# A change to a kernel

A Trainium2 kernel in raw Bass. Each change is traced through the code before it is run; then its result is given, and at the end why.

## The inputs

From the reference program:

~~~python
D_MODEL = 1024
BATCH = 1
SEQ = 512
DEPTH = 1
DEC_BATCH = 8
DEC_SEQ = 8
PAST_LEN = 2048
PAGE_SIZE = 128
M_HEADS = 4
M_HEAD_DIM = 128
M_WIDTH = M_HEADS * M_HEAD_DIM
M_CHUNK = 64
CONV_WIDTH = 4
QK_WIDTH = 2 * M_WIDTH
A_HEADS = 4
A_HEAD_DIM = 128
A_GROUP_WIDTH = A_HEADS * A_HEAD_DIM
WINDOWS = (128, 512, 2048)
DILATIONS = (1, 4, 16)
N_GROUPS = 3
A_OUT_WIDTH = A_GROUP_WIDTH
IN_SPLITS = (QK_WIDTH, M_WIDTH, M_WIDTH, M_HEADS, M_HEADS) + (A_GROUP_WIDTH,) * (3 * N_GROUPS) + (D_MODEL, D_MODEL)
D_IN = sum(IN_SPLITS)
P_HEADS = 8
P_QDIM = 256
P_HALF = P_QDIM // 2
P_NKEYS = 128
P_EXPERTS = P_NKEYS * P_NKEYS
P_TOPK = 16
P_TOKEN_BLOCK = 256
RMS_EPS = 1e-6
kernel_name = 'hybrid_mlstm_dilated_attn_peer_step'
~~~

The reference program's inputs, by name, type and shape:

~~~text
x_prompt: float32 [1, 512, 1024]
x_sample: float32 [8, 8, 1024]
cache_win0_kv: float32 [1, 8, 128, 2, 4, 128]
cache_win1_kv: float32 [1, 8, 512, 2, 4, 128]
cache_win2_kv: float32 [1, 8, 2048, 2, 4, 128]
state_mlstm_C: float32 [1, 8, 4, 128, 128]
state_mlstm_n: float32 [1, 8, 4, 128]
state_mlstm_m: float32 [1, 8, 4]
state_conv: float32 [1, 8, 3, 1024]
c_prompt: float32 [1, 1024]
c_sample: float32 [8, 1024]
w_ada: float32 [1, 1024, 6144]
b_ada: float32 [1, 6144]
g_pre1: float32 [1, 1024]
g_post1: float32 [1, 1024]
g_pre2: float32 [1, 1024]
g_post2: float32 [1, 1024]
w_in: float32 [1, 1024, 8712]
conv_w: float32 [1, 4, 1024]
conv_b: float32 [1, 1024]
b_igate: float32 [1, 4]
b_fgate: float32 [1, 4]
mh_norm_g: float32 [1, 512]
w_a: float32 [1, 512, 1024]
w_b: float32 [1, 512, 1024]
w_out: float32 [1, 1024, 1024]
peer_wq: float32 [1, 1024, 2048]
peer_k1: float32 [1, 128, 128]
peer_k2: float32 [1, 128, 128]
peer_u: float32 [1, 16384, 1024]
peer_v: float32 [1, 16384, 1024]
~~~

## The kernel

This version passes the check below. Parts that the changes do not touch are left out, as marked.

~~~python
from contextlib import ExitStack
import numpy as np
import concourse.bass as bass
from concourse import mybir
F32 = mybir.dt.float32
U32 = mybir.dt.uint32
ALU = mybir.AluOpType
ACT = mybir.ActivationFunctionType
AX = mybir.AxisListType.X
P = 128
D = 1024
KD = D // P
SEQ = 512
PT = SEQ // P
NS, LS = 8, 8
TS = NS * LS
T = SEQ + TS
TH = T // 2
H = 4
G = 3
WINDOWS = (128, 512, 2048)
DILATIONS = (1, 4, 16)
RES = (1, 4, 8)
CW = 4
PH = 8
TOPK = 16
NKEYS = 128
SLOTS = PH * TOPK
EPS = 1e-6
SCALE = float(P) ** -0.5
# ... lines 31 to 36 stand in the diff
    return P if i < PT else TS
def heads_of(i):
    return PH if i < PT else PH // 2
def tile_cols(i):
    return slice(i * P, i * P + tile_rows(i))
# ... lines 42 to 46 left out
def constants():
# ... lines 48 to 55 left out
    for q in range(2):
        own = q * 4 + (row // LS) % 4
        at = row % LS
# ... lines 59 to 86 left out
def broadcast_mid(ap, n, at):
    dims = [list(x) for x in ap.ap]
    return bass.AP(ap.tensor, ap.offset, dims[:at] + [[0, n]] + dims[at:])
# ... lines 90 to 95 left out
def roll_pieces(d):
    out = []
    for g in range(G):
        w, n = WINDOWS[g], max(1, WINDOWS[g] // 256)
        size = (w - LS) * D // n
        for s in range(NS):
            for c in range(n):
                at = c * size
# ... lines 104 to 106 left out
class Chain:
    def __init__(self, eng, sem):
        self.eng, self.sem, self.n = eng, sem, 0
    def step(self, ins):
        self.n += 1
        ins.then_inc(self.sem, 1)
        self.eng.wait_ge(self.sem, self.n)
def modulated_input(nc, k, d, n, held):
# ... lines 115 to 117 left out
    with ExitStack() as ctx:
        sb = lambda n, s, dt=F32: ctx.enter_context(nc.sbuf_tensor(n, s, dt))
# ... lines 120 to 126 left out
        ms = sb("ada_ms", [P, NCH])
        rt = sb("ada_rt", [P, NCH])
        ready = [k.sem(f"ada_w_ready{r}") for r in range(len(ORDER))]
        s_c, s_pad, s_silu, s_mm, s_part, s_fold, s_mod, s_chain, s_ident, s_const, s_x, s_sq, s_ms, s_rt, s_xn, s_tr, s_ev, s_in, s_shift = (
            k.sem("ada_" + name) for name in ("c", "pad", "silu", "mm", "part", "fold", "mod", "chain", "ident", "const", "x",
                                              "sq", "ms", "rt", "xn", "turned", "taken", "input", "shift"))
        ps = k.ps
# ... lines 134 to 262 left out
class LateModulation:
    CHUNKS = 4 * D // CHUNK
    FIRST = 2 * D // CHUNK
    SLOTS = 1
    BANK = 7
    def __init__(self, nc, k, d, ctx):
        sb = lambda n, s: ctx.enter_context(nc.sbuf_tensor(n, s, F32, side="right"))
# ... lines 270 to 272 left out
        self.rows = sb("late_rows", [P, D])
        self.ready = [k.sem(f"late_w_ready{r}") for r in range(self.SLOTS)]
        self.s_mm, self.s_in, self.s_taken, self.s_rows, self.s_out = (
            k.sem("late_" + n) for n in ("mm", "in", "taken", "rows", "out"))
# ... lines 277 to 296 left out
        rows, gain = self.rows, self.gain
# ... lines 298 to 308 left out
    def store(self, sp):
        sp.wait_ge(self.s_rows, 3)
        for j in range(4):
            dst = self.d["rows"].rearrange("n a (w j x) -> n (a w) j x", w=2, j=4)[:, :, j, :]
            sp.dma_start(dst, self.rows[32 * j:32 * j + NC, :].rearrange("n (w x) -> n w x", x=P)).then_inc(self.s_out, 16)
        sp.wait_ge(self.s_out, 64)
def weight_ring(nc, k, name, ctx, slots, side=None):
    ring = Shared()
    ring.w = ctx.enter_context(nc.sbuf_tensor(name + "_ring", [P, slots, KD, CHUNK], F32, side=side))
# ... lines 318 to 320 left out
def project(nc, k, name, rhsT, jobs, early=None, late=None, masks=None, samples=None):
    units = []
    for n, (kind, _, _) in enumerate(jobs):
# ... lines 324 to 327 left out
    with ExitStack() as ctx:
        held = early or weight_ring(nc, k, name, ctx, NR)
        wring, ready, slots = held.w, held.ready, held.slots
        s_mm, s_ev, s_half, s_whole = (k.sem(f"{name}_{n}") for n in ("mm", "taken", "half", "whole"))
        folded = [u for u, (n, j) in enumerate(units) if jobs[n][0] == "token" and j == PT]
        ps = k.ps
        with nc.Block() as block:
            @block.gpsimd
            def _(pool):
                for u in range(len(units)):
                    if k.rolls:
                        pool.wait_ge(s_mm, u + 1)
                        dst, src = k.rolls.pop()
# ... lines 341 to 358 left out
            def _(pe):
                for u, (n, j) in enumerate(units):
# ... lines 361 to 373 left out
                    for c in range(KD):
                        on = dict(start=c == 0, stop=c == KD - 1)
# ... lines 376 to 420 left out
        def take(act, j, r, res, g=g):
# ... lines 422 to 424 left out
class Masks:
    def __init__(self, nc, k, d, ctx):
        self.d = d
        self.tile = ctx.enter_context(nc.sbuf_tensor("pa_masks", [P, G, SEQ], F32))
        self.loaded = k.sem("pa_masks")
# ... lines 430 to 433 left out
class MlstmProjections:
    SLOTS = 2
    BANK = 6
    WIDE = CHUNK // 2
    def __init__(self, nc, k, d, m, ctx):
        self.k, self.m = k, m
        self.ring = ctx.enter_context(nc.sbuf_tensor("mp_ring", [P, self.SLOTS, KD, self.WIDE], F32))
        self.ready = [k.sem(f"mp_w_ready{r}") for r in range(self.SLOTS)]
        self.s_mm, self.s_taken = k.sem("mp_mm"), k.sem("mp_taken")
        self.weights = d["w_mlstm"]
        self.loads = 6
        self.pieces, self.last = [], []
# ... lines 446 to 449 left out
    def load(self, sp, loads):
        for n in loads:
            if n >= self.SLOTS:
                sp.wait_ge(self.s_mm, self.last[n - self.SLOTS])
            sp.dma_start(self.ring[:, n % self.SLOTS], self.weights[n]).then_inc(self.ready[n % self.SLOTS], 16)
    def product(self, pe, count):
        for u in range(self.done_pe, self.done_pe + count):
# ... lines 457 to 461 left out
            w, hT, bank = self.ring[:, n % self.SLOTS], self.k.hT, self.BANK + u % 2
            for c in range(KD):
                on = dict(start=c == 0, stop=c == KD - 1)
# ... lines 465 to 471 left out
    def take(self, act, count):
        m = self.m
        for u in range(self.done_act, self.done_act + count):
            n, j = self.pieces[u]
            res = self.k.ps[:, self.BANK + u % 2, :]
            act.wait_ge(self.s_mm, u + 1)
            if n < 4:
                b = 2 * n + j // 2
                if j % 2 == 0:
                    ins = act.activation(m.raw[:, b, CW - 1:CW - 1 + TH], res[:, 0:TH], ACT.Copy)
                else:
                    act.activation(m.raw[:, b, CW - 1 + TH:CW - 1 + SEQ], res[:, 0:SEQ - TH], ACT.Copy)
# ... lines 484 to 491 stand in the diff
    steps = [(i, h) for i in range(PT) for h in range(H)]
    N = len(steps)
    with ExitStack() as ctx:
        sb = lambda n, s, dt=F32: ctx.enter_context(nc.sbuf_tensor(n, s, dt))
# ... lines 496 to 499 left out
        den = sb("pa_den", [P, N])
        rden = sb("pa_rden", [P, N])
        s_s, s_max, s_exp, s_norm, s_t, s_te, s_pv, s_o, s_chain, s_kv = (
            k.sem("pa_" + n) for n in ("scores", "max", "exp", "norm", "turned", "turned_taken", "pv",
                                       "out", "chain", "kv"))
        ps = k.ps
# ... lines 506 to 509 left out
        with nc.Block() as block:
            @block.sync
            def _(sp):
                mp.load(sp, range(mp.SLOTS))
                for g in range(G):
                    mp.load(sp, range(mp.SLOTS + g, mp.SLOTS + g + 1))
                    sp.dma_start(d["kT_p"][g], a.qk[:, (2 * g + 1) * H:(2 * g + 2) * H, :]).then_inc(s_kv, 16)
# ... lines 517 to 520 left out
            def _(pool):
                for s in range(N):
                    pool.wait_ge(s_t, s + 1)
                    for _ in range(min(3 if s else 4, len(k.rolls))):
                        dst, src = k.rolls.pop()
                        pool.dma_start(dst, src).then_inc(k.s_roll, 16)
# ... lines 527 to 601 left out
class SampleAttention:
# ... lines 603 to 607 left out
    SR = 3
    QUADS = 2
    AQ = NS // QUADS
    QT = AQ * LS
    OLD, NEW = G * P, G * TS
# ... lines 613 to 616 left out
        sb = lambda n, s: ctx.enter_context(nc.sbuf_tensor(n, s, F32))
# ... lines 618 to 625 left out
        self.mx, self.nb, self.den, self.rden = (sb("sa_" + n, [P, self.QUADS]) for n in ("mx", "nb", "den", "rden"))
# ... lines 627 to 633 left out
    def load(self, sp, jobs):
        d, ring = self.d, self.ring
        for n in jobs:
# ... lines 637 to 643 left out
            else:
                for g in sorted({g for g, _ in units}):
                    mine = [(u, r) for u, (g_, r) in enumerate(units) if g_ == g]
                    at, first, many = mine[0][0], mine[0][1], len(mine)
                    dst = ring[:, n % self.SR, at * H * P:(at + many) * H * P].rearrange("p (r n) -> p r n", r=many)
# ... lines 649 to 653 left out
    def places(self, n, g):
        QT = self.QT
        o = [u[0] for u in self.ALL].index(g) * H * QT + QT - LS
        step = H * QT + 1
# ... lines 658 to 680 left out
    def zeros(self, pe, bank, first, n):
        for h in range(H):
            pe.matmul(self.k.ps[h * self.QT:(h + 1) * self.QT, bank, first:first + n], self.spread[:, 0, self.NW * self.QT:],
                      self.k.hT[:, 0, 0:n], start=True, stop=False, skip_group_check=True)
# ... lines 685 to 697 left out
    def product(self, pe, n):
        ps, QT = self.k.ps, self.QT
# ... lines 700 to 703 left out
        for part, units in enumerate(self.UNITS):
# ... lines 705 to 707 left out
            for u, (g, r) in enumerate(units):
                last = s % self.AQ == self.AQ - 1 and r == RES[g] - 1 and (v == 0 or g == G - 1)
                for h in range(H):
                    rows = slice(h * QT, (h + 1) * QT)
                    o = ps[rows, self.OUT, q * P:(q + 1) * P] if v else ps[rows, self.SCORES + q, g * P:(g + 1) * P]
                    at = (w + 1) * QT - (s % self.AQ + 1) * LS
# ... lines 714 to 719 left out
        smask, ps, sc, OLD, NEW = self.smask, self.k.ps, self.sc, self.OLD, self.NEW
# ... lines 721 to 740 left out
    def turn(self, pe):
        OLD, sc, ident = self.OLD, self.sc, self.k.ident
# ... lines 743 to 748 left out
    def take_new(self, act):
        ps, pN = self.k.ps, self.pN
# ... lines 751 to 753 left out
        act.activation(self.pT[:].rearrange("p a n -> p (a n)"),
                       ps[:, self.TURNED:self.TURNED + 2, :].rearrange("p b n -> p (b n)")[:, 0:self.QUADS * G * P],
                       ACT.Copy).then_inc(self.s_taken, 1)
# ... lines 757 to 766 left out
    def take_sums(self, act):
        act.wait_ge(self.s_used, 2 * NS * self.PARTS)
        act.activation(self.sc[:, 0, 0:self.QUADS * P], self.k.ps[:, self.OUT, 0:self.QUADS * P],
                       ACT.Copy).then_inc(self.s_taken, 1)
# ... lines 771 to 783 left out
    def store_new(self, sp):
        k, d = self.k, self.d
        for g in range(G):
            sp.dma_start(d["kT_s"][g], k.qkS[:, (2 * g + 1) * H:(2 * g + 2) * H, :]).then_inc(self.s_out, 16)
        sp.dma_start(d["v_s"], k.vS[0:TS]).then_inc(self.s_out, 16)
    def stored(self, sp):
        sp.wait_ge(self.s_out, 16 * (G + 1))
A_, W_, E_, X_ = range(4)
GATES = ((1, 0), (1, 1), (0, 0), (0, 1))
CG_LOADS = NS * SampleAttention.PARTS
def conv_and_gates(nc, k, d, m, sa):
    RAWS = NS * (CW - 1 + LS)
    with ExitStack() as ctx:
        sb = lambda n, s, dt=F32: ctx.enter_context(nc.sbuf_tensor(n, s, dt))
# ... lines 798 to 804 left out
        carry = sb("cg_carry", [H, T])
        restart = sb("cg_restart", [H, T])
        ig, fg, lf, e, bb = (placed(nc, "cg_" + n, [H, T], k.keep + 4 * T * j)
                             for j, n in enumerate(("ig", "fg", "lf", "e", "b")))
        mt = carry
        WIDE = CHUNK // 2
        ow = placed(nc, "cg_ow", [P, KD, WIDE], k.keep + 4 * T * 5)
        s_wg, ow_ready, s_om, s_ot = k.sem("cg_wg_ready"), k.sem("cg_ow_ready"), k.sem("cg_o_mm"), k.sem("cg_o_taken")
        mprev = sb("cg_mprev", [H, PT + NS])
        mlast = sb("cg_mlast", [H, PT + NS])
# ... lines 815 to 822 stand in the diff
            @block.sync
            def _(sp):
                sp.dma_start(wg[:], d["w_gates"]).then_inc(s_wg, 16)
                for dst, src in ((state[:], "stateT"), (cw[:], "conv_w"), (gb[:], "b_gates")):
                    sp.dma_start(dst, d[src]).then_inc(s_in, 16)
                sp.dma_start(ow[:], d["w_mlstm"][6]).then_inc(ow_ready, 16)
                for dst, src in ((m0[:], "m0"), (carry[:], "c_carry"), (restart[:], "c_restart")):
                    sp.dma_start(dst, d[src]).then_inc(s_in, 16)
                sa.load(sp, range(sa.SR))
                for dst, src in ((m.tri[:], "c_tri"), (m.stri[:], "c_stri"), (m.mhg[:], "mh_norm_g")):
                    sp.dma_start(dst, d[src]).then_inc(m.s_const, 16)
# ... lines 834 to 838 left out
                sp.dma_start(d["conv_p"], newp[:]).then_inc(s_out, 16)
                sp.dma_start(d["conv_s"], news[:]).then_inc(s_out, 16)
                sa.load(sp, range(4 * sa.PARTS, 6 * sa.PARTS))
                sp.wait_ge(s_mn, 2)
                sp.dma_start(d["m_new"], m.new[:]).then_inc(m.s_new, 16)
                sa.load(sp, range(6 * sa.PARTS, CG_LOADS))
                sp.wait_ge(s_out, 32)
# ... lines 846 to 852 stand in the diff
                ins.then_inc(s_sc, 1)
                pool.wait_ge(s_sc, 1)
            @block.tensor
            def _(pe):
# ... lines 857 to 875 left out
                for n in range(4):
                    sa.product(pe, n)
# ... lines 878 to 889 stand in the diff
                mm.then_inc(s_tr, 1)
                for n in range(5, NS - 1):
# ... lines 892 to 896 left out
            def _(act):
                chain = Chain(act, s_one)
                act.wait_ge(s_gm, 1)
                act.wait_ge(s_in, 6 * 16)
# ... lines 901 to 906 left out
                def output_gates(us):
                    for u in us:
# ... lines 909 to 911 left out
                        act.activation(m.o[0:r, j, o:o + WIDE], ps[0:r, 1 + u % 3, 0:WIDE], ACT.Copy).then_inc(s_ot, 1)
# ... lines 913 to 916 left out
                gate_rows(0, ig).then_inc(s_f, 1)
                def silu(b):
                    act.wait_ge(s_cv, b + 1)
                    act.activation(m.qk[:, b, :], m.qk[:, b, :], ACT.Silu).then_inc(s_silu, 1)
# ... lines 921 to 925 left out
                silu(2)
                silu(3)
# ... lines 928 to 934 stand in the diff
                output_gates(range(6, 7))
                silu(5)
# ... lines 937 to 941 left out
            def _(dve):
# ... lines 943 to 945 left out
                dve.wait_ge(s_in, 6 * 16)
# ... lines 947 to 969 left out
                def gate_rows():
# ... lines 971 to 975 left out
                    first = lambda t: t[:, SEQ:T].rearrange("h (s l) -> h s l", s=NS)[:, :, 0]
                    dve.tensor_copy(e[:], ig[:])
                    chain.step(dve.tensor_tensor(mprev[:, PT:], first(lf), m0[:], ALU.add))
                    chain.step(dve.tensor_tensor(first(e), first(e), mprev[:, PT:], ALU.max))
                    chain.step(dve.tensor_tensor(fg[:], lf[:], restart[:], ALU.add))
                    chain.step(dve.tensor_tensor_scan(mt[:], fg[:], e[:], 0.0, ALU.add, ALU.max))
                    mtp, mts = rows(mt)
                    bp, bs = rows(bb)
# ... lines 984 to 987 left out
                    chain.step(dve.tensor_tensor(m.M[:], mt[:], bb[:], ALU.subtract))
# ... lines 989 to 1003 stand in the diff
                convolution(0)
# ... lines 1005 to 1023 left out
class Merge:
# ... lines 1025 to 1028 left out
    def __init__(self, nc, k, d, o, ctx):
        self.k, self.d, self.o = k, d, o
        self.sig = ctx.enter_context(nc.sbuf_tensor("mg_sig", [P, 2, GROUPED], F32))
        self.s_gate, self.s_branch, self.s_sig, self.s_taken, self.s_add = (
            k.sem("mg_" + n) for n in ("gate", "branch", "sigmoid", "taken", "add"))
# ... lines 1034 to 1061 left out
    def take(self, dve, t):
# ... lines 1063 to 1065 left out
        dst = merged[:, b, :] if t < KD else sig
        dve.tensor_tensor(dst, self.k.ps[:, self.BRANCH, self.COLS], sig, ALU.mult).then_inc(self.s_taken, 1)
# ... lines 1068 to 1070 left out
def mlstm_and_merge(nc, k, d, m, sa, o):
    LAST = NCH - 1
    before_sums = lambda c: 2 * c - 1
    after_sums = lambda c: 2 * c
# ... lines 1075 to 1084 stand in the diff
        kw = sb("ml_kw", [P, H, P])
        iw = sb("ml_iw", [P, H, P])
        hn = sb("ml_hn", [P, H, P])
        dn = sb("ml_dn", [P, H])
        rd = sb("ml_rd", [P, H])
        ss = sb("ml_ss", [P, H])
        ms = sb("ml_ms", [P, H])
        rt = sb("ml_rt", [P, H])
        qm = placed(nc, "ml_qm", [P, H, NS * (TS + LS)], m.at_rows)
        vm = placed(nc, "ml_vm", [TS, H, NS, P], m.at_qk)
        mg = Merge(nc, k, d, o, ctx)
        s_in, s_pre, s_e, s_w, s_s, s_mid, s_iw, s_h1, s_ms, s_rt, s_hn, s_tr, s_tt, s_c, s_vm, s_su, s_sc, s_dec, s_z, s_qm, s_out, s_chain = (
            k.sem("ml_" + n) for n in ("in", "pre", "expo", "w", "s", "mid", "inter", "sum", "ms", "root", "h", "turned",
                                       "turned_taken", "state", "vmask", "seq_update", "seq_state", "decayed", "zero",
                                       "qmask", "out", "chain"))
# ... lines 1100 to 1110 stand in the diff
                mg.load(sp, 1)
                cache(NS)
# ... lines 1113 to 1121 left out
                sp.wait_ge(sa.s_used, 2 * NS * sa.PARTS)
                for n in range(2):
# ... lines 1124 to 1147 stand in the diff
                ins.then_inc(s_qm, 1)
# ... lines 1149 to 1162 stand in the diff
                    r, cols = tile_rows(c), tile_cols(c)
                    if c >= 1:
                        pe.wait_ge(s_c, c)
                        pe.wait_ge(s_iw, c)
                        pe.wait_ge(s_h1, c)
                    for h in range(H):
                        o = h * P
                        pe.transpose(ps[0:r, 0, o:o + P], m.qk[:, H + h, cols], k.ident[:])
                        pe.matmul(ps[0:r, 1, o:o + r], k.sel[:, o:o + r], m.M[:, cols], start=True, stop=True)
                        mm = pe.matmul(ps[0:r, 2, o:o + r], m.qk[:, H + h, cols], m.qk[:, h, cols],
                                       start=True, stop=True)
                    mm.then_inc(s_pre, 1)
                def sums(c):
# ... lines 1176 to 1206 stand in the diff
                    pe.wait_ge(s_hn, c + 1)
                    if c >= 1:
                        pe.wait_ge(s_tt, c)
                    for h in range(H):
                        mm = pe.transpose(ps[:, 4, h * P:h * P + r], hn[0:r, h, :], k.ident[0:r, 0:r])
                    mm.then_inc(s_tr, 1)
                def update(h):
                    if h >= 2:
                        pe.wait_ge(s_sc, h)
                    vh = vm[:, h].rearrange("p s n -> p (s n)")
                    for half in range(2):
                        mm = pe.matmul(ps[:, UPDATE[h][half], :], kw[0:TS, h, :], vh[:, half * CHUNK:(half + 1) * CHUNK],
# ... lines 1219 to 1240 left out
                pe.wait_ge(s_h1, NCH)
# ... lines 1242 to 1255 left out
            def _(act):
# ... lines 1257 to 1259 left out
                for c in range(NCH):
                    r, cols = tile_rows(c), tile_cols(c)
                    act.wait_ge(s_e, c + 1)
                    for h in range(H):
                        ins = act.activation(w[0:r, h, 0:r], w[0:r, h, 0:r], ACT.Exp, bias=m.cols[0:r, c, A_, h:h + 1])
# ... lines 1265 to 1268 left out
                        mg.sigmoid(act, before_sums(c))
                    if c == LAST:
# ... lines 1271 to 1277 stand in the diff
                    if c == LAST:
                        sa.take_out(act)
                        mg.sigmoid(act, TAIL)
                    act.wait_ge(s_ms, c + 1)
                    act.activation(rt[0:r], ms[0:r], ACT.Sqrt).then_inc(s_rt, 1)
                    act.wait_ge(s_tr, c + 1)
                    act.wait_ge(m.s_const, 48)
                    for h in range(H):
                        ins = act.activation(k.hmT[:, h, cols], ps[:, 4, h * P:h * P + r], ACT.Copy,
# ... lines 1287 to 1291 left out
            def _(dve):
# ... lines 1293 to 1296 left out
                for c in range(NCH):
# ... lines 1298 to 1300 left out
                    dve.tensor_tensor(w[0:r, :, 0:r], broadcast_mid(mask, H, 1), by_head(1, r)[:, :, 0:r],
                                      ALU.subtract).then_inc(s_e, 1)
                    for h in range(H):
                        dve.tensor_scalar(kw[0:r, h, :], by_head(0, r)[:, h, :], m.cols[0:r, c, X_, h:h + 1], None,
                                          ALU.mult)
                    dve.wait_ge(s_w, c + 1)
                    dve.tensor_tensor(sT[0:r, :, 0:r], w[0:r, :, 0:r], by_head(2, r)[:, :, 0:r],
# ... lines 1308 to 1311 left out
                    elif c < LAST:
                        sa.lay(dve, NS + 2 * c)
# ... lines 1314 to 1335 stand in the diff
                    for h in range(H):
                        ins = dve.scalar_tensor_tensor(hn[0:r, h, :], hn[0:r, h, :], rd[0:r, h:h + 1],
                                                       m.o[0:r, c, h * P:(h + 1) * P], ALU.mult, ALU.mult)
                    chain.step(ins)
                    for h in range(H):
                        ins = dve.tensor_tensor_reduce(iw[0:r, h, :], hn[0:r, h, :], hn[0:r, h, :], 1.0, 0.0, ALU.mult,
                                                       ALU.add, ss[0:r, h:h + 1])
                    chain.step(ins)
                    dve.tensor_scalar(ms[0:r], ss[0:r], 1.0 / P, EPS, ALU.mult, ALU.add).then_inc(s_ms, 1)
                    mg.take(dve, after_sums(c))
                    if c == LAST:
                        mg.take(dve, TAIL)
                    dve.wait_ge(s_rt, c + 1)
                    chain.step(dve.reciprocal(rd[0:r], rt[0:r]))
# ... lines 1350 to 1364 stand in the diff
                    mg.take(dve, TAIL + 1 + h)
                for t in range(TAIL + 1 + H, mg.UNITS):
                    mg.take(dve, t)
GROUP = 2
GROUPED = GROUP * P
REST = T - GROUPED
# ... lines 1371 to 1374 left out
QUERY_BANK, SCORE_BANK, SUM_BANK, SIDE_BANK = 0, 1, 2, 6
# ... lines 1376 to 1393 left out
    u, step = divmod(g - SIDE_FIRST, 3)
    return (u + SIDE_EARLY, step) if 0 <= u < 2 * KD - SIDE_EARLY and step < 2 else None
def side_product(g):
    b, step = divmod(g - SIDE_FIRST - 3 * (2 * KD - SIDE_EARLY), 2)
    return b if 0 <= b < KD and step == 0 else None
def side_tile(g):
    i, step = divmod(g - SIDE_FIRST - 3 * (2 * KD - SIDE_EARLY) - 2 * KD, 14)
    return (i + GROUP, step) if 0 <= i < NCH - GROUP else None
RING = 10
BATCH = 2
# ... lines 1404 to 1407 left out
WIDE = RING + 2
# ... lines 1409 to 1415 left out
def output_and_experts(nc, k, d, e, front):
    with ExitStack() as ctx:
        sb = lambda n, s, dt=F32: ctx.enter_context(nc.sbuf_tensor(n, s, dt))
        ring, gate2, fy = e.ring, e.gf[:, 0:2], e.gf[:, 2]
        ss = sb("op_ss", [P, 2, NCH, 2])
        ms = sb("op_ms", [P, 2, NCH])
        rt = sb("op_rt", [P, 2, NCH])
        rs = sb("op_rs", [P, 2, NCH])
        s_mm, s_sq, s_ms, s_rt, s_y1, s_x1, s_h2, s_tr, s_tt = (
            k.sem("op_" + n) for n in ("mm", "square", "ms", "root", "taken", "x1", "h2", "turned", "turned_taken"))
# ... lines 1426 to 1453 left out
        arrived = [k.sem(f"pr_row{r}") for r in range(WIDE)]
        s_keys, s_in, s_q, s_qt, s_sc, s_sct, s_nt, s_ex, s_idx, s_dot, s_gel, s_dg, s_v, s_cf, s_fsq, s_fms, s_frt, s_ft, s_y, s_out, s_chain, s_act = (
            k.sem("pr_" + n) for n in ("keys", "in", "query", "query_taken", "scores", "scores_taken", "top", "exp",
# ... lines 1457 to 1461 left out
        ps = k.ps
# ... lines 1463 to 1470 left out
        with nc.Block() as block:
# ... lines 1472 to 1547 left out
            def _(pe):
                def query(r, piece):
                    cols = query_span(r, piece)
# ... lines 1551 to 1808 left out
            def _(dve):
# ... lines 1810 to 1860 left out
                def finish(i):
                    r, kind, bank = tile_rows(i), int(i == PT), SUM_BANK + 2 * (i % GROUP)
# ... lines 1863 to 1879 left out
                def trunk_of(i):
                    r, rows, bank = tile_rows(i), front.rows_s if i == PT else front.rows_p, 2 * i if i < GROUP else SIDE_BANK
# ... lines 1882 to 1884 left out
                    for n in range(2):
                        cols = slice(n * CHUNK, (n + 1) * CHUNK)
# ... lines 1887 to 1896 left out
                def input_of(i):
                    r, rows = tile_rows(i), front.rows_s if i == PT else front.rows_p
# ... lines 1899 to 1904 left out
                def rest_merged(u):
                    dst = side_sig[1] if u % 2 else front.rest[:, u // 2, :]
                    dve.wait_ge(s_sig, u + 1)
                    dve.wait_ge(s_branch, u + 1)
                    dve.tensor_tensor(dst, ps[:, SIDE_BANK + 1, 0:REST], side_sig[u % 2], ALU.mult).then_inc(s_taken, 1)
# ... lines 1910 to 1956 left out
def build(nc, d):
    with ExitStack() as ctx:
        sb = lambda n, s, dt=F32, c=ctx: c.enter_context(nc.sbuf_tensor(n, s, dt))
# ... lines 1960 to 1965 left out
        k.sem = early_sem
        k.ps = ctx.enter_context(nc.psum_tensor("ps", [P, 8, 512], F32))
        k.ident = sb("ident", [P, P])
# ... lines 1969 to 1979 left out
        with ExitStack() as att, ExitStack() as beside:
# ... lines 1981 to 1988 left out
            with ExitStack() as pa:
                a = Shared()
                a.qk = sb("a_qk", [P, 2 * G * H, SEQ], F32, pa)
# ... lines 1992 to 1997 left out
                o.unit = ctx.enter_context(nc.sbuf_tensor("side_unit", [P, 2, KD + H, P], F32, side="right"))
                o.merged = ctx.enter_context(nc.sbuf_tensor("merged", [P, KD, GROUPED], F32, side="right"))
# ... lines 2000 to 2006 stand in the diff
            nc.clear_and_free_semaphores(k.early)
            nc.all_engine_barrier()
            k.sem = lambda n: ctx.enter_context(nc.semaphore(n))
# ... lines 2010 to 2012 left out
            o.s_w = [k.sem(f"op_w{n}") for n in range(2)]
            o.unit_ready = [k.sem(f"side_unit_ready{u}") for u in range(2)]
            ls = lambda n, s: att.enter_context(nc.sbuf_tensor(n, s, F32))
# ... lines 2016 to 2023 stand in the diff
            conv_and_gates(nc, k, d, m, sa)
            raws.close()
# ... lines 2026 to 2031 left out
        e.wq_ready = k.sem("pr_wq_ready")
        e.first = trunk[:, 0:4, 0:GROUPED]
# ... lines 2034 to 2041 left out
        o.s_xr = [k.sem(f"op_x{i}") for i in range(GROUP, NCH)]
        o.s_r, o.s_x, o.s_rs = k.sem("op_rows"), k.sem("op_x"), k.sem("op_sample_rows")
        output_and_experts(nc, k, d, e, o)
def kernel(**inputs):
# ... lines 2046 to 2048 left out
    W = H * P
    w_in = a["w_in"][0]
    at = np.cumsum([0, 2 * W, W, W, H, H] + [W] * (3 * G) + [D, D]).tolist()
# ... lines 2052 to 2060 left out
    ins = {
# ... lines 2062 to 2070 left out
        "b_gates": np.tile(np.concatenate([np.stack([a["b_igate"][0], a["b_fgate"][0]], 1),
                                           np.zeros((32 - H, 2), np.float32)]), (4, 1)),
        "w_merge": np.stack([np.concatenate([by_row(part(14 + br)[:, o:o + P]), by_row(a[name][0][:, o:o + P])], 1)
                             for o in range(0, D, P) for br, name in enumerate(("w_a", "w_b"))]),
# ... lines 2075 to 2081 stand in the diff
        "peer_wq": chunks(a["peer_wq"][0], 2 * P),
        "keysT": np.stack([a["peer_k1"][0].T, a["peer_k2"][0].T], 1),
        "uv": np.concatenate([a["peer_u"][0], a["peer_v"][0]], 1),
# ... lines 2085 to 2091 left out
    ins["kcacheA"] = np.concatenate(kc[:2], 2)
    ins["kcacheB"] = kc[2]
    ins.update(constants())
# ... lines 2095 to 2101 stand in the diff
    nc = bacc.Bacc("TRN2", target_bir_lowering=False, num_devices=1)
    d = {n: nc.dram_tensor("in_" + n, x.shape, mybir.dt.from_np(x.dtype), kind="ExternalInput").ap()
         for n, x in ins.items()}
    d.update({n: nc.dram_tensor("out_" + n, s, F32, kind="ExternalOutput").ap() for n, s in outs.items()})
    d["rows"] = nc.dram_tensor("rows", (NC, 4, D), F32, kind="Internal").ap()
    build(nc, d)
    res = run_bass_kernel_spmd(nc, [{"in_" + n: x for n, x in ins.items()}], core_ids=[0]).results[0]
    r = {n: np.asarray(res["out_" + n]).reshape(s) for n, s in outs.items()}
    win_p, win_s = [], []
    for g in range(G):
# ... lines 2112 to 2114 left out
        win_p.append(np.stack([keys, vals], 1)[SEQ - keep:][None, None])
        nk = r["kT_s"][g].transpose(2, 1, 0).reshape(NS, LS, H, P)
# ... lines 2117 to 2125 stand in the diff
~~~

## The check

Each version is built for the chip and then run in the instruction-level simulator with its race detector on. The run must end, and the outputs must be finite and agree with the reference within bounds. A version can fail by a data race, a semaphore race, a deadlock, NaN or inf, wrong values, a read of memory that it has not written, or a refusal by the build. The simulator fills memory that was never written with NaN and refuses most reads of bytes that still belong to an earlier tile.

## Change 1, to the kernel above

~~~diff
--- before.py
+++ after.py
@@ -31,6 +31,8 @@
 NEG = -1e30
 NC = NS + 1
 CHUNK = 512
+WITH = P + 1
+STEP = P + 2
 NR = 3
 NCH = PT + 1
 def tile_rows(i):
@@ -484,8 +486,9 @@
                     out = m.rawS[:, b].rearrange("p (s l) -> p s l", s=NS)[:, :, CW - 1:CW - 1 + LS]
                     ins = act.activation(out, res[:, SEQ - TH:TH].rearrange("p (s l) -> p s l", s=NS), ACT.Copy)
             else:
-                r, o = tile_rows(j), n % 2 * self.WIDE
-                ins = act.activation(m.v[0:r, j, o:o + self.WIDE], res[0:r, 0:self.WIDE], ACT.Copy)
+                r, first = tile_rows(j), n % 2 * H // 2
+                ins = act.activation(m.v[0:r, j, first:first + H // 2, 0:P],
+                                     res[0:r, 0:self.WIDE].rearrange("p (h n) -> p h n", n=P), ACT.Copy)
             ins.then_inc(self.s_taken, 1)
         self.done_act += count
 def prompt_attention(nc, k, d, a, m):
@@ -815,8 +818,10 @@
         s_in, s_st, s_gm, s_gt, s_lf, s_f, s_cv, s_silu, s_rows, s_exp, s_tr, s_chain, s_out, s_new, s_mn, s_sc = (
             k.sem("cg_" + n) for n in ("in", "state", "gate_mm", "gate_taken", "logf", "f_abs", "conv", "silu", "rows",
                                        "exp", "turned", "chain", "out", "new", "mnew", "kscale"))
-        s_one = k.sem("cg_act")
+        s_one, s_zero = k.sem("cg_act"), k.sem("cg_rows_zero")
         ps = k.ps
+        def row_of(kind):
+            return m.rows[32 * kind:32 * kind + H]
         def rows(t):
             return t[:, 0:SEQ].rearrange("h (c t) -> h c t", c=PT), t[:, SEQ:T].rearrange("h (s l) -> h s l", s=NS)
         with nc.Block() as block:
@@ -846,7 +851,8 @@
             @block.gpsimd
             def _(pool):
                 sa.zero(pool)
-                pool.memset(m.ones[:], 1.0)
+                pool.memset(m.rows, 0.0).then_inc(s_zero, 1)
+                pool.memset(m.v[:, :, :, P:WITH], 1.0)
                 pool.wait_ge(s_silu, 2 * H)
                 for b in range(H, 2 * H):
                     ins = pool.tensor_scalar(m.qk[:, b, :], m.qk[:, b, :], SCALE, None, ALU.mult)
@@ -878,12 +884,10 @@
                     output_gate(n + 2)
                 sa.product(pe, 4)
                 pe.wait_ge(s_exp, 1)
+                kinds = k.ident[:].rearrange("p (a x) -> p a x", x=32)[:, :, 0:H]
                 for c in range(NCH):
                     r = tile_rows(c)
-                    for kind in range(4):
-                        o = (c * 4 + kind) * H
-                        mm = pe.matmul(ps[0:r, 4, o:o + H], m.rows[:, kind, tile_cols(c)], k.ident[0:H, 0:H],
-                                       start=True, stop=True)
+                    pe.matmul(ps[0:r, 4, c * 4 * H:(c + 1) * 4 * H], m.rows[:, tile_cols(c)], kinds, start=True, stop=True)
                 for h in range(H):
                     mm = pe.matmul(ps[:, 0, h * (PT + NS):(h + 1) * (PT + NS)], k.sel[:, h * P:(h + 1) * P],
                                    m.decay[:], start=True, stop=True)
@@ -928,7 +932,7 @@
                 output_gates(range(4, 5))
                 act.wait_ge(s_rows, 1)
                 for kind in (W_, E_, X_):
-                    act.activation(m.rows[:, kind, :], m.rows[:, kind, :], ACT.Exp)
+                    act.activation(row_of(kind), row_of(kind), ACT.Exp)
                 act.activation(m.decay[:], m.decay[:], ACT.Exp).then_inc(s_exp, 1)
                 output_gates(range(5, 6))
                 silu(4)
@@ -989,15 +993,16 @@
                     Mp, Ms = rows(m.M)
                     dve.tensor_copy(mlast[:, 0:PT], Mp[:, :, P - 1])
                     dve.tensor_copy(mlast[:, PT:], Ms[:, :, LS - 1])
-                    chain.step(dve.tensor_tensor(m.rows[:, A_, :], ig[:], bb[:], ALU.subtract))
-                    chain.step(dve.tensor_scalar(m.rows[:, E_, :], mt[:], -1.0, None, ALU.mult))
+                    dve.wait_ge(s_zero, 1)
+                    chain.step(dve.tensor_tensor(row_of(A_), ig[:], bb[:], ALU.subtract))
+                    chain.step(dve.tensor_scalar(row_of(E_), mt[:], -1.0, None, ALU.mult))
                     for kind, sign in ((W_, 0), (X_, 1)):
-                        outp, outs = rows(m.rows[:, kind, :])
+                        outp, outs = rows(row_of(kind))
                         if kind == W_:
                             dve.tensor_tensor(outp, broadcast_mid(mprev[:, 0:PT], P, 2), Mp, ALU.subtract)
                             dve.tensor_tensor(outs, broadcast_mid(mprev[:, PT:], LS, 2), Ms, ALU.subtract)
                         else:
-                            ap_, as_ = rows(m.rows[:, A_, :])
+                            ap_, as_ = rows(row_of(A_))
                             dve.tensor_tensor(outp, ap_, broadcast_mid(mlast[:, 0:PT], P, 2), ALU.subtract)
                             dve.tensor_tensor(outs, as_, broadcast_mid(mlast[:, PT:], LS, 2), ALU.subtract)
                     dve.tensor_tensor(m.decay[:], mprev[:], mlast[:], ALU.subtract).then_inc(s_rows, 1)
@@ -1075,10 +1080,8 @@
     TAIL = 2 * LAST + 1
     with ExitStack() as ctx:
         sb = lambda n, s, dt=F32: ctx.enter_context(nc.sbuf_tensor(n, s, dt))
-        C = sb("ml_C", [P, H, P])
-        n_ = sb("ml_n", [P, H])
-        C0 = sb("ml_C0", [P, NS, H, P])
-        n0 = sb("ml_n0", [P, NS, H])
+        C = sb("ml_C", [P, H, STEP])
+        C0 = sb("ml_C0", [P, NS, H, STEP])
         tri, stri, mhg = m.tri, m.stri, m.mhg
         w = sb("ml_w", [P, H, P])
         sT = sb("ml_sT", [P, H, P])
@@ -1100,11 +1103,16 @@
         ps = k.ps
         UPDATE = ((1, 2), (3, 7), (1, 2), (3, 7))
         by_head = lambda bank, r: ps[0:r, bank, :].rearrange("p (h t) -> p h t", h=H)
+        INTRA, INTER, NEXT = 1, 2, 3
+        def summed(bank, h, r):
+            at = (bank, h * STEP) if h < H - 1 else (0, (bank - INTRA) * STEP)
+            return ps[0:r, at[0], at[1]:at[1] + WITH]
+        def early_heads(bank, r):
+            return ps[0:r, bank, 0:(H - 1) * STEP].rearrange("p (h n) -> p h n", n=STEP)
         with nc.Block() as block:
             @block.sync
             def _(sp):
                 sp.dma_start(C0[:], d["C0"]).then_inc(s_in, 16)
-                sp.dma_start(n0[:], d["n0"]).then_inc(s_in, 16)
                 def cache(n):
                     sa.load(sp, range(n * sa.PARTS, (n + 1) * sa.PARTS))
                 mg.load(sp, 0)
@@ -1124,24 +1132,21 @@
                     sp.dma_start(o.w[:, n], d["w_out"][n]).then_inc(o.s_w[n], 16)
                 sp.wait_ge(s_c, PT)
                 sp.dma_start(d["C_p"], C[:]).then_inc(s_out, 16)
-                sp.dma_start(d["n_p"], n_[:]).then_inc(s_out, 16)
                 sa.store_new(sp)
                 for t in range(TAIL, mg.UNITS - 2):
                     mg.load(sp, t + 2)
                 sp.wait_ge(s_sc, 1 + H)
                 sp.dma_start(d["C_s"], C0[:]).then_inc(s_out, 16)
-                sp.dma_start(d["n_s"], n0[:]).then_inc(s_out, 16)
                 for t in range(mg.UNITS, mg.UNITS + 2):
                     mg.load(sp, t)
-                sp.wait_ge(s_out, 64)
+                sp.wait_ge(s_out, 32)
                 sp.wait_ge(m.s_new, 16)
                 sa.stored(sp)
             @block.gpsimd
             def _(pool):
                 pool.memset(C[:], 0.0).then_inc(s_z, 1)
-                pool.memset(n_[:], 0.0).then_inc(s_z, 1)
                 pool.memset(qm[:], 0.0).then_inc(s_z, 1)
-                pool.wait_ge(s_z, 3)
+                pool.wait_ge(s_z, 2)
                 for h in range(H):
                     out = qm[:, h, :].rearrange("p (s r) -> p s r", r=TS + LS)[:, :, 0:LS]
                     ins = pool.tensor_copy(out, m.qk[:, h, SEQ:T].rearrange("p (s l) -> p s l", s=NS))
@@ -1149,14 +1154,15 @@
                 pool.wait_ge(s_qm, 1)
                 pool.wait_ge(s_pre, NCH)
                 for h in range(H):
-                    pool.tensor_tensor(vm[:, h], broadcast_mid(m.v[0:TS, LAST, h * P:(h + 1) * P], NS, 1),
+                    pool.tensor_tensor(vm[:, h], broadcast_mid(m.v[0:TS, LAST, h, 0:P], NS, 1),
                                        broadcast_mid(k.block[:], P, 2), ALU.mult).then_inc(s_vm, 1)
-                pool.wait_ge(s_in, 32)
+                pool.wait_ge(s_in, 16)
                 pool.wait_ge(s_mid, NCH)
                 dec = m.dcols[:, :, PT:].rearrange("p h s -> p s h")
                 for s in range(NS):
-                    pool.tensor_tensor(C0[:, s], C0[:, s], broadcast_mid(dec[:, s], P, 2), ALU.mult)
-                pool.tensor_tensor(n0[:], n0[:], dec, ALU.mult).then_inc(s_dec, 1)
+                    both = C0[:, s, :, 0:WITH]
+                    ins = pool.tensor_tensor(both, both, broadcast_mid(dec[:, s], WITH, 2), ALU.mult)
+                ins.then_inc(s_dec, 1)
             @block.tensor
             def _(pe):
                 def scores(c):
@@ -1176,31 +1182,20 @@
                     r, cols = tile_rows(c), tile_cols(c)
                     pe.wait_ge(s_s, c + 1)
                     if c == 0:
-                        pe.wait_ge(s_z, 3)
+                        pe.wait_ge(s_z, 2)
                     if c == LAST:
                         pe.wait_ge(s_qm, 1)
-                        pe.wait_ge(s_in, 32)
+                        pe.wait_ge(s_in, 16)
                     for h in range(H):
-                        o = h * P
-                        vh = m.v[0:r, c, o:o + P]
-                        pe.matmul(ps[0:r, 1, o:o + P], sT[0:r, h, 0:r], vh, start=True, stop=True)
-                        pe.matmul(ps[0:r, 0, h:h + 1], sT[0:r, h, 0:r], m.ones[0:r, 0:1], start=True, stop=True)
+                        vh = m.v[0:r, c, h, 0:WITH]
+                        pe.matmul(summed(INTRA, h, r), sT[0:r, h, 0:r], vh, start=True, stop=True)
                         if c < LAST:
-                            pe.matmul(ps[0:r, 2, o:o + P], m.qk[:, h, cols], C[:, h, :], start=True, stop=True)
-                            pe.matmul(ps[0:r, 0, H + h:H + h + 1], m.qk[:, h, cols], n_[:, h:h + 1],
-                                      start=True, stop=True)
-                            pe.matmul(ps[:, 3, o:o + P], kw[0:r, h, :], vh, start=True, stop=True)
-                            mm = pe.matmul(ps[:, 0, 2 * H + h:2 * H + h + 1], kw[0:r, h, :], m.ones[0:r, 0:1],
-                                           start=True, stop=True)
+                            pe.matmul(summed(INTER, h, r), m.qk[:, h, cols], C[:, h, 0:WITH], start=True, stop=True)
+                            mm = pe.matmul(summed(NEXT, h, P), kw[0:r, h, :], vh, start=True, stop=True)
                         else:
                             for s in range(NS):
-                                on = dict(start=s == 0, stop=s == NS - 1)
-                                q = qm[:, h, s * TS:(s + 1) * TS]
-                                pe.matmul(ps[0:r, 2, o:o + P], q, C0[:, s, h, :], **on)
-                            for s in range(NS):
-                                on = dict(start=s == 0, stop=s == NS - 1)
-                                q = qm[:, h, s * TS:(s + 1) * TS]
-                                mm = pe.matmul(ps[0:r, 0, H + h:H + h + 1], q, n0[:, s, h:h + 1], **on)
+                                mm = pe.matmul(summed(INTER, h, r), qm[:, h, s * TS:(s + 1) * TS], C0[:, s, h, 0:WITH],
+                                               start=s == 0, stop=s == NS - 1)
                     mm.then_inc(s_mid, 1)
                 def turn(c):
                     r = tile_rows(c)
@@ -1271,7 +1266,7 @@
                         sa.take_sums(act)
                     act.wait_ge(s_mid, c + 1)
                     for h in range(H):
-                        ins = act.activation(iw[0:r, h, :], by_head(2, r)[:, h, :], ACT.Copy,
+                        ins = act.activation(iw[0:r, h, :], summed(INTER, h, r)[:, 0:P], ACT.Copy,
                                              scale=m.cols[0:r, c, W_, h:h + 1])
                     ins.then_inc(s_iw, 1)
                     mg.sigmoid(act, after_sums(c))
@@ -1314,22 +1309,27 @@
                     if c >= 1:
                         mg.take(dve, before_sums(c))
                     dve.wait_ge(s_mid, c + 1)
-                    chain.step(dve.tensor_tensor(dn[0:r], ps[0:r, 0, H:2 * H], m.cols[0:r, c, W_, :], ALU.mult))
-                    chain.step(dve.tensor_tensor(dn[0:r], ps[0:r, 0, 0:H], dn[0:r], ALU.add))
+                    some, last = slice(0, H - 1), slice(H - 1, H)
+                    dve.tensor_tensor(dn[0:r, some], early_heads(INTER, r)[:, :, P], m.cols[0:r, c, W_, some], ALU.mult)
+                    chain.step(dve.tensor_tensor(dn[0:r, last], summed(INTER, H - 1, r)[:, P:WITH], m.cols[0:r, c, W_, last],
+                                                 ALU.mult))
+                    dve.tensor_tensor(dn[0:r, some], early_heads(INTRA, r)[:, :, P], dn[0:r, some], ALU.add)
+                    chain.step(dve.tensor_tensor(dn[0:r, last], summed(INTRA, H - 1, r)[:, P:WITH], dn[0:r, last], ALU.add))
                     chain.step(dve.scalar_tensor_tensor(dn[0:r], dn[0:r], -1.0, dn[0:r], ALU.mult, ALU.max))
                     chain.step(dve.tensor_tensor(dn[0:r], dn[0:r], m.cols[0:r, c, E_, :], ALU.max))
                     chain.step(dve.reciprocal(rd[0:r], dn[0:r]))
                     if c < LAST:
                         for h in range(H):
                             dc = m.dcols[:, h, c:c + 1]
-                            dve.scalar_tensor_tensor(C[:, h, :], C[:, h, :], dc, ps[:, 3, h * P:(h + 1) * P],
-                                                     ALU.mult, ALU.add)
-                        chain.step(dve.tensor_tensor(n_[:], n_[:], m.dcols[:, :, c], ALU.mult))
-                        dve.tensor_tensor(n_[:], n_[:], ps[:, 0, 2 * H:3 * H], ALU.add).then_inc(s_c, 1)
+                            ins = dve.scalar_tensor_tensor(C[:, h, 0:WITH], C[:, h, 0:WITH], dc, summed(NEXT, h, P),
+                                                           ALU.mult, ALU.add)
+                        ins.then_inc(s_c, 1)
                     dve.wait_ge(s_iw, c + 1)
                     if c >= 1:
                         dve.wait_ge(s_tr, c)
-                    dve.tensor_tensor(hn[0:r], iw[0:r], by_head(1, r), ALU.add).then_inc(s_h1, 1)
+                    dve.tensor_tensor(hn[0:r, some], iw[0:r, some], early_heads(INTRA, r)[:, :, 0:P], ALU.add)
+                    dve.tensor_tensor(hn[0:r, H - 1], iw[0:r, H - 1], summed(INTRA, H - 1, r)[:, 0:P],
+                                      ALU.add).then_inc(s_h1, 1)
                     dve.wait_ge(s_h1, c + 1)
                     if c == 0:
                         dve.wait_ge(m.s_o, 1)
@@ -1350,15 +1350,15 @@
                     dve.tensor_tensor(hn[0:r], hn[0:r], broadcast_mid(rd[0:r], P, 2), ALU.mult).then_inc(s_hn, 1)
                     if 1 <= c < LAST:
                         sa.lay(dve, NS + 2 * c + 1)
-                dve.wait_ge(s_in, 32)
+                dve.wait_ge(s_in, 16)
                 dve.wait_ge(s_dec, 1)
                 dve.wait_ge(s_su, 1)
-                dve.tensor_tensor(n0[:].rearrange("p s h -> p h s"), n0[:].rearrange("p s h -> p h s"),
-                                  ps[:, 0, 0:H * NS].rearrange("p (h s) -> p h s", h=H), ALU.add).then_inc(s_sc, 1)
+                n0 = C0[:, :, :, P].rearrange("p s h -> p h s")
+                dve.tensor_tensor(n0, n0, ps[:, 0, 0:H * NS].rearrange("p (h s) -> p h s", h=H), ALU.add).then_inc(s_sc, 1)
                 for h in range(H):
                     dve.wait_ge(s_su, h + 2)
                     for half in range(2):
-                        dst = C0[:, 4 * half:4 * half + 4, h, :]
+                        dst = C0[:, 4 * half:4 * half + 4, h, 0:P]
                         ins = dve.tensor_tensor(dst, dst, ps[:, UPDATE[h][half], :].rearrange("p (s n) -> p s n", n=P),
                                                 ALU.add)
                     ins.then_inc(s_sc, 1)
@@ -2000,7 +2000,7 @@
                 k.keep = nc.sbuf_top
                 ms = lambda n, s: ml.enter_context(nc.sbuf_tensor(n, s, F32, side="right"))
                 m = Shared()
-                m.v, m.o = ms("m_v", [P, NCH, H * P]), ms("m_o", [P, NCH, H * P])
+                m.v, m.o = ms("m_v", [P, NCH, H, STEP]), ms("m_o", [P, NCH, H * P])
                 rs = lambda n, s: raws.enter_context(nc.sbuf_tensor(n, s, F32, side="right"))
                 m.raw, m.rawS = rs("m_raw", [P, 2 * H, CW - 1 + SEQ]), rs("m_rawS", [P, 2 * H, NS * (CW - 1 + LS)])
                 prompt_attention(nc, k, d, a, m)
@@ -2016,8 +2016,9 @@
             m.at_qk = aligned(nc.sbuf_base)
             m.qk = ls("m_qk", [P, 2 * H, T])
             m.at_rows = aligned(nc.sbuf_base)
-            m.rows, m.M, m.decay = ls("m_rows", [H, 4, T]), ls("m_M", [H, T]), ls("m_decay", [H, PT + NS])
-            m.cols, m.dcols, m.ones = ls("m_cols", [P, NCH, 4, H]), ls("m_dcols", [P, H, PT + NS]), ls("m_ones", [P, 1])
+            m.rows = ls("m_rows", [P, 4, T])[:, 0, :]
+            m.M, m.decay = ls("m_M", [H, T]), ls("m_decay", [H, PT + NS])
+            m.cols, m.dcols = ls("m_cols", [P, NCH, 4, H]), ls("m_dcols", [P, H, PT + NS])
             m.tri, m.stri, m.mhg = ls("m_tri", [P, P]), ls("m_stri", [P, TS]), ls("m_mhg", [P, H])
             m.new = ls("m_new", [H, 1 + NS])
             m.s_const, m.s_new, m.s_o = k.sem("m_const"), k.sem("m_new_out"), k.sem("m_output_gate")
@@ -2075,7 +2076,9 @@
         "conv_w": np.concatenate([a["conv_w"][0], a["conv_b"]]).reshape(CW + 1, 2 * H, P).transpose(2, 1, 0),
         "stateT": a["state_conv"][0].reshape(NS, CW - 1, 2 * H, P).transpose(3, 2, 0, 1),
         "m0": a["state_mlstm_m"][0].T,
-        "C0": a["state_mlstm_C"][0].transpose(2, 0, 1, 3), "n0": a["state_mlstm_n"][0].transpose(2, 0, 1),
+        "C0": np.concatenate([a["state_mlstm_C"][0].transpose(2, 0, 1, 3),
+                              a["state_mlstm_n"][0].transpose(2, 0, 1)[..., None],
+                              np.zeros((P, NS, H, STEP - WITH), np.float32)], 3),
         "mh_norm_g": a["mh_norm_g"][0].reshape(H, P).T,
         "w_out": chunks(a["w_out"][0]),
         "w_out_b": np.stack([by_row(a["w_out"][0][:, o:o + P]) for o in range(0, D, P)]),
@@ -2095,7 +2098,7 @@
     ins = {n: np.ascontiguousarray(x) for n, x in ins.items()}
     outs = {
         "y_p": (SEQ, D), "y_s": (TS, D), "kT_p": (G, P, H, SEQ), "v_p": (G, P, PT, W), "kT_s": (G, P, H, TS),
-        "v_s": (TS, G, W), "C_p": (P, H, P), "n_p": (P, H), "C_s": (P, NS, H, P), "n_s": (P, NS, H),
+        "v_s": (TS, G, W), "C_p": (P, H, STEP), "C_s": (P, NS, H, STEP),
         "m_new": (H, 1 + NS), "conv_p": (P, 2 * H, CW - 1), "conv_s": (P, 2 * H, NS, CW - 1),
         **{f"win{g}_s": (NS, (WINDOWS[g] - LS) * D) for g in range(G)},
     }
@@ -2117,9 +2120,9 @@
         nv = r["v_s"][:, g].reshape(NS, LS, H, P)
         old = r[f"win{g}_s"].reshape(NS, WINDOWS[g] - LS, 2, H, P)
         win_s.append(np.concatenate([old, np.stack([nk, nv], 2)], 1)[None])
-    C_s = r["C_s"].transpose(1, 2, 0, 3)[None]
+    C_s, n_s = r["C_s"][..., 0:P].transpose(1, 2, 0, 3)[None], r["C_s"][..., P].transpose(1, 2, 0)[None]
     return (r["y_p"][None], r["y_s"].reshape(NS, LS, D), *win_p,
-            r["C_p"].transpose(1, 0, 2)[None, None], r["n_p"].T[None, None], r["m_new"][:, 0][None, None],
+            r["C_p"][..., 0:P].transpose(1, 0, 2)[None, None], r["C_p"][..., P].T[None, None], r["m_new"][:, 0][None, None],
             r["conv_p"].transpose(2, 1, 0).reshape(1, 1, CW - 1, 2 * W), *win_s,
-            C_s, r["n_s"].transpose(1, 2, 0)[None], r["m_new"][:, 1:].T[None],
+            C_s, n_s, r["m_new"][:, 1:].T[None],
             r["conv_s"].transpose(2, 3, 1, 0).reshape(1, NS, CW - 1, 2 * W))
~~~

### Trace

1. Hunks in order.
- Constants: `WITH = 129`, `STEP = 130`.
- `take`: `m.v` gains a head axis.
- `conv_and_gates`: adds `s_zero` and `row_of`. Pool zeroes `m.rows` and writes ones to column 128 of `m.v`. One matmul per c goes into bank 4. ACT and DVE use `row_of`.
- `mlstm_and_merge`: `C` and `C0` absorb `n_` and `n0`. `summed` and `early_heads` map banks 0 to 3. Totals become `s_in` 16, `s_z` 2 and `s_out` 32. The decay, denominator, state update and `hn` sum are rewritten.
- `build` and host: `m.v` and `m.rows` reshaped, `m.ones` gone, packed `C0` input, outputs `C_p` and `C_s`.

2. `take`: does `first` land right? n=4 gives `0*4//2 = 0`, and n=5 gives `1*4//2 = 2`. `res[0:r, 0:256]` with n=128 becomes [r,2,128], and the destination `m.v[0:r, j, first:first + 2, 0:P]` is [r,2,128]. For j=4, r is 64. Heads 0,1 and then 2,3 are filled for every j. Column 128 is left for Pool.

3. Who writes column 128 before PE reads it? `pool.memset(m.v[:, :, :, P:WITH], 1.0)` runs in the earlier function's block. Pool then issues the scale ops and waits on `s_sc`. PE reads `m.v[0:r, c, h, 0:WITH]` in the block of `mlstm_and_merge`, after the first block has ended. Writers of columns 0..127 belong to prompt attention. Column 129 is never read: PE stops at 129 columns and `vm` reads `0:P`.

4. `m.rows`: `ls("m_rows", [P, 4, T])[:, 0, :]` is [128,576]. The allocation keeps 4*576*4 = 9216 bytes per partition. `qm` is placed at `m.at_rows` and needs 4*8*72*4 = 9216 bytes, so the reservation matches exactly.

5. Rows used: A_ at 0..3, W_ at 32..35, E_ at 64..67, X_ at 96..99. Are the other 112 rows defined? `pool.memset(m.rows, 0.0).then_inc(s_zero, 1)` covers all 128. DVE issues `dve.wait_ge(s_zero, 1)` before its first row write, so the memset cannot overwrite results. ACT waits on `s_rows`, and PE on `s_exp`; the chain Pool, DVE, ACT, PE orders the zeroed rows too. DVE's X_ op reads `ap_` and `mlast`, both at partition 0, and writes at 96. The inputs share a quadrant, so the Trainium skill's VectorE hang rule for two SBUF inputs in different quadrants does not apply.

6. The merged matmul: `kinds` is ident seen as [128,4,32] and cut to [128,4,4]. Output column 4a+x is the sum over p of rows[p,t]*ident[p,32a+x], which is rows[32a+x,t]. The old column was `(c * 4 + kind) * H + h`; the new range starts at `c*16` with the same inner order. At c=0 it is 0..15, at c=2 32..47, at c=4 64..79 with r=64. Output is written [r,16] against moving [128,4,4]: 16 elements each. No printed line shows whether the builder wants equal ranks. The dropped `mm` is reassigned by the decay loop before `mm.then_inc(s_tr, 1)`.

7. Could zero times infinity arise from joining kinds? Unused rows are zero. Used rows were already contracted against zeros of a 4x4 identity within a kind, so inf in one would already have spoilt its neighbours. A_ is `ig - bb`, and the restart term goes only into `fg` on the printed lines. No new source of NaN appears.

8. PSUM layout. `summed(1,h)` is bank 1 at 0, 130, 260, each 129 wide, ending at 389. `summed(2,·)` and `summed(3,·)` match in banks 2 and 3. Head 3 goes to bank 0 at 0, 130 and 260, ending at 389. All stay under 512.

9. Bank 0 also receives the k transposes. Are they consumed before `sums(0)` writes there? DVE reads `by_head(0, r)` for `kw`, and later issues the `sT` op behind `s_s`; PE waits `s_s >= c+1`. Before scores(1), PE waits `s_c`, `s_iw`, `s_h1` at 1. `s_c` covers NEXT in banks 3 and 0, `s_iw` covers ACT's INTER in banks 2 and 0, and `s_h1` covers INTRA in banks 1 and 0 plus the earlier denominator reads. At c=2 the waits are 2, at c=4 they are 4, and `s_c` reaches 4 from c=0..3. The later updates wait `s_h1` at 5, behind DVE's own `s_iw` wait.

10. Accumulation at c=4: INTER for h runs s=0..7 with start only at 0. For h=3 the INTRA result sits in bank 0 at 0..128, and the INTER start clears bits across bank 0. The Trainium skill (PSUM page) says such a start clears bits and leaves data; INTRA is already complete and no further accumulation targets it. Each INTER group ends before another start hits its bank. This is sound.

11. ACT against DVE after `s_mid`: ACT reads `summed(INTER, h, r)[:, 0:P]` in bank 2 and then bank 0, while DVE reads `early_heads(INTER, r)[:, :, P]` in bank 2 and bank 0. Nothing orders them. Earlier ACT read bank 2 while DVE read bank 0. The Trainium skill's PSUM page says that two engines in one bank and quadrant collide, reads against reads included, so silicon is exposed. Under the stated check the question is whether its detector counts a pair of reads. These leave every byte unchanged, and no printed line shows such a pair being refused. This remains the open risk.

12. Denominator: [r,3] times `m.cols[..., some]`, then head 3, then a chain wait; the two additions repeat that. Covering several ops with the last one's increment relies on in-order VectorE completion; the skill calls its queue strict FIFO. Each op has one PSUM input.

13. State: `C*dc + NEXT` over 129 columns gives n as column 128, since `kw` times ones is the old n sum. `pool.memset(C[:], 0.0)` also defines column 129, which `C_p` stores. DVE writes follow PE's reads through `s_mid`, and the next reads follow `s_c` through scores.

14. Counters: `s_z` has two increments, C and qm, with waits of 2. `s_in` has one DMA, with waits of 16 on PE, Pool and DVE. `s_out` has C_p and C_s, total 32. No printed wait keeps 32 for `s_in` or 64 for `s_out`.

15. Decay: `C0[:, s, :, 0:WITH]` is [128,4,129], and `broadcast_mid(dec[:, s], WITH, 2)` matches. Pool waits `s_mid` 5, so PE has finished C0. The last op carries `s_dec`, and each core works on its own partitions. DVE waits `s_dec` and then adds n in column 128 and C in `0:P`. `C_s` waits `s_sc` 5.

16. Host: C is (P,NS,H,P), n gets a trailing axis and zeros supply one column: 130. Outputs slice `0:P` and index `P`, with transposes matching the old ones. Growth is 160 bytes for `m.v` and roughly 130 for C0 and C net; the total cannot be formed.

17. Weighing: indices, counts and layouts agree. The riskiest new access is the ACT and DVE pair of reads in banks 2 and 0; against PE's writes it is closed by `pe.wait_ge(s_iw, c)` with `pe.wait_ge(s_h1, c)`, but between the two readers only their being reads protects it. The forecast is a pass, with a bank conflict as the main alternative and the rank mismatch in step 6 behind it.

Verdict before the run: it passes the check (chance of passing: 73 in 100).

### Result

The version failed with a data race.

~~~text
PsumBankConflict: PSUM bank conflict (core 0): Activation READ(ps) and the earlier DVE READ(ps) both use PSUM bank 2, partitions 0-31, and nothing orders them: the earlier instruction is DVE instruction #356 and engine Activation is only synchronized with DVE instructions through #349.
Prior Instruction I-4707 : DVE TensorTensor wait:S[ml_mid]>=1 out=[dt.float32@ml_dn_set:[[4, 128], [1, 3]]] in=[dt.float32@ps_set+1152:[[4096, 128], [130, 3]], dt.float32@m_cols_set+4:[[80, 128], [1, 3]]] op=AluOpType.mult 
Current Instruction I-4535 : ACT Activation wait:S[ml_mid]>=1 out=[dt.float32@ml_iw_set:[[512, 128], [1, 128]]] in=[dt.float32@ps_set+1024:[[4096, 128], [1, 128]], 0, dt.float32@m_cols_set+4:[[80, 128], [1, 1]], 0] func=ActivationFunctionType.Copy 
~~~

## Why change 1 failed

Another version passed the same check. Against the failing version (the hunks that bear on the fault; 2 others are left out):

~~~diff
--- before.py
+++ after.py
@@ -1086,8 +1086,8 @@
         w = sb("ml_w", [P, H, P])
         sT = sb("ml_sT", [P, H, P])
         kw = sb("ml_kw", [P, H, P])
-        iw = sb("ml_iw", [P, H, P])
-        hn = sb("ml_hn", [P, H, P])
+        iw = sb("ml_iw", [P, H, STEP])
+        hn = sb("ml_hn", [P, H, STEP])
         dn = sb("ml_dn", [P, H])
         rd = sb("ml_rd", [P, H])
         ss = sb("ml_ss", [P, H])
@@ -1104,9 +1104,10 @@
         UPDATE = ((1, 2), (3, 7), (1, 2), (3, 7))
         by_head = lambda bank, r: ps[0:r, bank, :].rearrange("p (h t) -> p h t", h=H)
         INTRA, INTER, NEXT = 1, 2, 3
+        LAST_HEAD = {INTRA: (0, 0), INTER: (4, 0), NEXT: (0, STEP)}
         def summed(bank, h, r):
-            at = (bank, h * STEP) if h < H - 1 else (0, (bank - INTRA) * STEP)
-            return ps[0:r, at[0], at[1]:at[1] + WITH]
+            bank, o = (bank, h * STEP) if h < H - 1 else LAST_HEAD[bank]
+            return ps[0:r, bank, o:o + WITH]
         def early_heads(bank, r):
             return ps[0:r, bank, 0:(H - 1) * STEP].rearrange("p (h n) -> p h n", n=STEP)
         with nc.Block() as block:
@@ -1266,7 +1267,7 @@
                         sa.take_sums(act)
                     act.wait_ge(s_mid, c + 1)
                     for h in range(H):
-                        ins = act.activation(iw[0:r, h, :], summed(INTER, h, r)[:, 0:P], ACT.Copy,
+                        ins = act.activation(iw[0:r, h, 0:WITH], summed(INTER, h, r), ACT.Copy,
                                              scale=m.cols[0:r, c, W_, h:h + 1])
                     ins.then_inc(s_iw, 1)
                     mg.sigmoid(act, after_sums(c))
@@ -1309,36 +1310,31 @@
                     if c >= 1:
                         mg.take(dve, before_sums(c))
                     dve.wait_ge(s_mid, c + 1)
-                    some, last = slice(0, H - 1), slice(H - 1, H)
-                    dve.tensor_tensor(dn[0:r, some], early_heads(INTER, r)[:, :, P], m.cols[0:r, c, W_, some], ALU.mult)
-                    chain.step(dve.tensor_tensor(dn[0:r, last], summed(INTER, H - 1, r)[:, P:WITH], m.cols[0:r, c, W_, last],
-                                                 ALU.mult))
-                    dve.tensor_tensor(dn[0:r, some], early_heads(INTRA, r)[:, :, P], dn[0:r, some], ALU.add)
-                    chain.step(dve.tensor_tensor(dn[0:r, last], summed(INTRA, H - 1, r)[:, P:WITH], dn[0:r, last], ALU.add))
-                    chain.step(dve.scalar_tensor_tensor(dn[0:r], dn[0:r], -1.0, dn[0:r], ALU.mult, ALU.max))
-                    chain.step(dve.tensor_tensor(dn[0:r], dn[0:r], m.cols[0:r, c, E_, :], ALU.max))
-                    chain.step(dve.reciprocal(rd[0:r], dn[0:r]))
                     if c < LAST:
                         for h in range(H):
-                            dc = m.dcols[:, h, c:c + 1]
-                            ins = dve.scalar_tensor_tensor(C[:, h, 0:WITH], C[:, h, 0:WITH], dc, summed(NEXT, h, P),
-                                                           ALU.mult, ALU.add)
+                            ins = dve.scalar_tensor_tensor(C[:, h, 0:WITH], C[:, h, 0:WITH], m.dcols[:, h, c:c + 1],
+                                                           summed(NEXT, h, P), ALU.mult, ALU.add)
                         ins.then_inc(s_c, 1)
                     dve.wait_ge(s_iw, c + 1)
                     if c >= 1:
                         dve.wait_ge(s_tr, c)
-                    dve.tensor_tensor(hn[0:r, some], iw[0:r, some], early_heads(INTRA, r)[:, :, 0:P], ALU.add)
-                    dve.tensor_tensor(hn[0:r, H - 1], iw[0:r, H - 1], summed(INTRA, H - 1, r)[:, 0:P],
+                    dve.tensor_tensor(hn[0:r, 0:H - 1, 0:WITH], iw[0:r, 0:H - 1, 0:WITH], early_heads(INTRA, r)[:, :, 0:WITH],
+                                      ALU.add)
+                    dve.tensor_tensor(hn[0:r, H - 1, 0:WITH], iw[0:r, H - 1, 0:WITH], summed(INTRA, H - 1, r),
                                       ALU.add).then_inc(s_h1, 1)
                     dve.wait_ge(s_h1, c + 1)
+                    den = hn[0:r, :, P]
+                    chain.step(dve.scalar_tensor_tensor(dn[0:r], den, -1.0, den, ALU.mult, ALU.max))
+                    chain.step(dve.tensor_tensor(dn[0:r], dn[0:r], m.cols[0:r, c, E_, :], ALU.max))
+                    chain.step(dve.reciprocal(rd[0:r], dn[0:r]))
                     if c == 0:
                         dve.wait_ge(m.s_o, 1)
                     for h in range(H):
-                        ins = dve.scalar_tensor_tensor(hn[0:r, h, :], hn[0:r, h, :], rd[0:r, h:h + 1],
+                        ins = dve.scalar_tensor_tensor(hn[0:r, h, 0:P], hn[0:r, h, 0:P], rd[0:r, h:h + 1],
                                                        m.o[0:r, c, h * P:(h + 1) * P], ALU.mult, ALU.mult)
                     chain.step(ins)
                     for h in range(H):
-                        ins = dve.tensor_tensor_reduce(iw[0:r, h, :], hn[0:r, h, :], hn[0:r, h, :], 1.0, 0.0, ALU.mult,
+                        ins = dve.tensor_tensor_reduce(iw[0:r, h, 0:P], hn[0:r, h, 0:P], hn[0:r, h, 0:P], 1.0, 0.0, ALU.mult,
                                                        ALU.add, ss[0:r, h:h + 1])
                     chain.step(ins)
                     dve.tensor_scalar(ms[0:r], ss[0:r], 1.0 / P, EPS, ALU.mult, ALU.add).then_inc(s_ms, 1)
~~~

The DVE instruction reads `ps_set+1152`, which is 2*512 + 128, with step 130 and count 3. That is `early_heads(INTER, r)[:, :, P]` in bank 2, inside the new `dn` product. The Activation instruction reads `ps_set+1024`, which is `summed(INTER, 0, r)[:, 0:P]`, also in bank 2. Both carry `wait:S[ml_mid]>=1`. PE's one increment at c=0 releases both engines, and nothing orders the two reads.

The deciding rule is in the message and on the skill's PSUM page: two engines must not use one bank and quadrant at once, reads against reads included.

The passing kernel kept the engines apart. ACT read bank 2 through `by_head(2, r)`, while DVE took its denominators and `n_` sums from bank 0, the C update from bank 3 and the intra part from bank 1.

The repair cures it. ACT alone reads INTER, copying 129 columns through `iw[0:r, h, 0:WITH]`. DVE takes `den = hn[0:r, :, P]` after `dve.wait_ge(s_iw, c + 1)`. `INTER: (4, 0)` moves head 3 out of bank 0, where DVE reads INTRA and NEXT.

A chip would be exposed too (not run). The page reports error 1004 and mostly wrong data for overlapping reads, and one increment releases both here.

The trace in hindsight. Step 11 found the exact pair and then left it open: "no printed line shows such a pair being refused". It had just cited the page's "reads against reads included", and the result shows that the check reports such a bank conflict as a data race. Step 17 assumed that "only their being reads protects it", which is no protection under that rule.

The printed code already settled it. ACT and DVE both wait on `s_mid`, both then read bank 2, and DVE's `dve.wait_ge(s_iw, c + 1)` comes only after its `dn` reads. Step 11 also named bank 0, where ACT's head 3 read meets DVE's reads of INTRA and NEXT. That second pair was likewise unordered, and `LAST_HEAD` removes it in the passing version.

Step 7 holds. The merged matmul could carry an infinity in one kind to the columns of the others, but the old matmul already multiplied it by the zeros within its kind and so made NaN. The passing version keeps the merged matmul.

To carry over. When a change moves a result to another PSUM bank or adds an engine as its reader, list for each bank which engines touch it between two waits. Treat two reads by ScalarE and VectorE in one bank and quadrant as a conflict unless a semaphore orders them.
